# A change to a kernel

A Trainium2 kernel in Tile for eight cores. Each change is traced through the code before it is run; then its result is given, and at the end why.

## The inputs

From the reference program:

~~~python
D_MODEL = 1024
BATCH = 1
SEQ = 512
DEPTH = 1
CTX_LEN = 256
GRID_W = 64
ATTN_HEADS = 8
ATTN_KV_HEADS = 2
ATTN_GROUP = ATTN_HEADS // ATTN_KV_HEADS
HEAD_DIM = 128
ROPE_AXIS_DIM = HEAD_DIM // 2
ROPE_THETA = 10000.0
Q_BLOCK = 128
GDN_HEADS = 8
GDN_DK = 128
GDN_DV = 128
GDN_CHUNK = 64
SHORT_CONV = 3
D_FF = 2816
FFN_CONV = 3
NORM_EPS = 1e-6
ATTN_Q_W = ATTN_HEADS * HEAD_DIM
ATTN_KV_W = ATTN_KV_HEADS * HEAD_DIM
GDN_QK_W = GDN_HEADS * GDN_DK
GDN_V_W = GDN_HEADS * GDN_DV
GDN_CONV_W = 2 * GDN_QK_W + GDN_V_W
IN_SPLITS = (ATTN_KV_W, ATTN_KV_W, GDN_CONV_W, 2 * GDN_HEADS, 2 * GDN_HEADS, ATTN_Q_W, GDN_V_W, 2 * D_MODEL)
CTX_COLS = 2 * ATTN_KV_W + GDN_CONV_W + 4 * GDN_HEADS
IN_COLS = CTX_COLS + ATTN_Q_W + GDN_V_W + 2 * D_MODEL
kernel_name = 'hybrid_gqa_gdn_convffn_prefix_block'
_drawn_inputs = setup_float32
def setup_float32(seed: int = 0) -> dict:
    key = jax.random.key(0)
    ks = jax.random.split(key, 22)
    f32 = jnp.float32
    def dense(k, shape, fan_in, s=1.0):
        return s * (fan_in ** -0.5) * jax.random.normal(k, shape, f32)
    dt = jnp.exp(jax.random.uniform(ks[10], (DEPTH, 2, GDN_HEADS), f32,
                                    minval=math.log(1e-3), maxval=math.log(1e-1)))
    return {
        'x': jax.random.normal(ks[0], (BATCH, SEQ, D_MODEL), f32),
        'c': jax.random.normal(ks[1], (BATCH, D_MODEL), f32),
        'ctx': jax.random.normal(ks[2], (BATCH, CTX_LEN, D_MODEL), f32),
        'c_ctx': jax.random.normal(ks[3], (D_MODEL,), f32),
        'w_mod': dense(ks[4], (DEPTH, D_MODEL, 6 * D_MODEL), D_MODEL, 0.5),
        'b_mod': 0.02 * jax.random.normal(ks[5], (DEPTH, 6 * D_MODEL), f32),
        'w_in': dense(ks[6], (DEPTH, D_MODEL, IN_COLS), D_MODEL),
        'q_norm_w': 1.0 + 0.05 * jax.random.normal(ks[7], (DEPTH, HEAD_DIM), f32),
        'k_norm_w': 1.0 + 0.05 * jax.random.normal(ks[8], (DEPTH, HEAD_DIM), f32),
        'conv_qkv_w': dense(ks[9], (DEPTH, SHORT_CONV, GDN_CONV_W), SHORT_CONV),
        'a_log': jnp.log(jax.random.uniform(ks[11], (DEPTH, 2, GDN_HEADS), f32, minval=1.0, maxval=16.0)),
        'dt_bias': dt + jnp.log(-jnp.expm1(-dt)),
        'gdn_norm_w': 1.0 + 0.05 * jax.random.normal(ks[12], (DEPTH, GDN_DV), f32),
        'w_pa': dense(ks[13], (DEPTH, ATTN_Q_W, D_MODEL), ATTN_Q_W),
        'w_pd': dense(ks[14], (DEPTH, GDN_V_W, D_MODEL), GDN_V_W),
        'w_out': dense(ks[15], (DEPTH, D_MODEL, D_MODEL), D_MODEL),
        'w_up': dense(ks[16], (DEPTH, D_MODEL, 2 * D_FF), D_MODEL),
        'ffn_conv_w': dense(ks[17], (DEPTH, FFN_CONV, 2 * D_FF), FFN_CONV),
        'ffn_conv_b': 0.02 * jax.random.normal(ks[18], (DEPTH, 2 * D_FF), f32),
        'w_down': dense(ks[19], (DEPTH, D_FF, D_MODEL), D_FF),
        'final_norm_w': 1.0 + 0.05 * jax.random.normal(ks[20], (D_MODEL,), f32),
    }
def setup_float32(seed=0):
    import zlib
    import numpy as np
    out = dict(_drawn_inputs(seed))
    spreads = {}
    factors = {'ctx': 5.821,
     'c_ctx': 3.131,
     'b_mod': 2.933,
     'q_norm_w': 8.0,
     'k_norm_w': 8.0,
     'gdn_norm_w': 8.0,
     'ffn_conv_b': 8.0}
    for name, (base, spread) in spreads.items():
        noise = np.random.default_rng([zlib.crc32(name.encode()), seed]).standard_normal(out[name].shape)
        drawn = base * np.exp(spread * noise) if base else spread * noise
        out[name] = jnp.asarray(drawn.astype(out[name].dtype))
    for name, factor in factors.items():
        out[name] = (out[name] * factor).astype(out[name].dtype)
    return out
def setup_inputs():
    return {k: jnp.asarray(v).astype(jnp.bfloat16) for k, v in setup_float32(0).items()}
~~~

## The kernel

This version passes the check below. Parts that the changes do not touch are left out, as marked.

~~~python
import numpy as np
import ml_dtypes
import concourse.bass as bass
from concourse import mybir
BF = mybir.dt.bfloat16
F32 = mybir.dt.float32
ALU = mybir.AluOpType
ACTF = mybir.ActivationFunctionType
AX = mybir.AxisListType
GROUPS = [list(range(8))]
EPS = 1e-6
ARENA = 206 * 1024
def input_shard_spec():
    r = ("core_a", "core_b", "hbm")
    return {
        "a_log": (None, None, r),
        "dt_bias": (None, None, r),
        "w_down": (None, r, None),
    }
def _consts():
    i = np.arange(128)
    ident = np.eye(128)
# ... lines 23 to 28 left out
    for d in range(2):
        col = (i % 2) == d
        tgt = i + (1 if d == 0 else -1)
        blocks.append(ident - ((i[None, :] == tgt[:, None]) & col[:, None]))
    for d in range(2):
        for lv in range(1, 7):
            b = 1 << lv
            cols = i[((i // b) % 2) == d]
            tgt = (cols // b) + (1 if d == 0 else -1)
            blocks.append((i[:, None] == cols[None, :]).astype(np.float64) - ((i[:, None] // b) == tgt[None, :]))
    cb = np.concatenate(blocks, axis=1).astype(ml_dtypes.bfloat16)
    pair = ((i[:, None] % 64) == (i[None, :] % 64)).astype(np.float32)
    n = 512
    rows = n // 64
    rid = np.repeat(np.arange(rows, dtype=np.float32), 64)
    cid = np.tile(np.arange(64, dtype=np.float32), rows)
    inv = (np.float32(10000.0) ** (-np.arange(0, 64, 2, dtype=np.float32) / np.float32(64))).astype(np.float32)
    ang = np.stack([rid[:, None] * inv, cid[:, None] * inv], axis=1)
    cos, sin = np.cos(ang), np.sin(ang)
    C = np.stack([cos, cos], axis=2).reshape(n, 128)
    S = np.stack([-sin, sin], axis=2).reshape(n, 128)
    C = C.reshape(4, 128, 128).transpose(1, 0, 2).reshape(128, 512)
    S = S.reshape(4, 128, 128).transpose(1, 0, 2).reshape(128, 512)
    cf = np.concatenate([pair, C, S], axis=1).astype(np.float32)
    return cb, cf
class Arena:
    def __init__(self, pool, size):
        self.pool, self.size, self.used, self.peak, self.where = pool, size, [], 0, {}
    def tile(self, shape, dt, name, a, b, at=None):
        n = int(np.prod(shape[1:])) * (4 if dt == F32 else 2)
        n = (n + 31) // 32 * 32
        busy = sorted((o, o + m) for o, m, x, y, _ in self.used if not (y < a or x > b))
        off = 0
        if at is not None:
            off = at
            assert all(hi <= off or off + n <= lo for lo, hi in busy), (name, off, n)
        for lo, hi in busy if at is None else ():
            if off + n <= lo:
                break
            off = max(off, hi)
        assert off + n <= self.size, (name, n, off, a, b)
        self.used.append((off, n, a, b, name))
        self.peak = max(self.peak, off + n)
        self.where[name] = off
        return self.pool.tile(list(shape), dt, name=name, offset=off)
def kernel(tc, ins, outs):
    nc = tc.nc
    cb_np, cf_np = _consts()
    cb_d = nc.inline_tensor(cb_np, name="cbconst")
    cf_d = nc.inline_tensor(cf_np, name="cfconst")
    eye_d = nc.inline_tensor(np.eye(8).astype(ml_dtypes.bfloat16), name="eyeconst")
    x = ins["x"][0]
    ctx = ins["ctx"][0]
    w_in = ins["w_in"][0]
    w_mod = ins["w_mod"][0]
    w_up = ins["w_up"][0]
    out = outs[0][0]
    A = nc.scalar
    V = nc.vector
    G = nc.gpsimd
    S = nc.sync
    PE = nc.tensor
    pid = S.partition_id()
    vpid = V.partition_id()
    from contextlib import ExitStack
    with ExitStack() as es:
        sb = es.enter_context(tc.sbuf_pool(name="sb", bufs=1))
        ps = es.enter_context(tc.psum_pool(name="ps", bufs=5))
        pf = es.enter_context(tc.psum_pool(name="pf", bufs=3))
        ar = Arena(sb, ARENA)
        def T(name, shape, dt=BF, st=None, to=None, at=None):
            return ar.tile(shape, dt, name, st, st if to is None else to, at)
        NOSYNC = mybir.DependencyInfo(mybir.DependencyClass.NoSync, mybir.DependencyReason.DATA)
        phase = {"pre": None, "cur": []}
        def table(name):
            pre = A.preload_act_table_set(name)
            for i_ in phase["cur"]:
                tc.add_manual_dep(pre.ins, i_.ins.name, NOSYNC, reason="act table order")
            phase["pre"], phase["cur"] = pre, [pre]
        def act(*a, **k):
            i_ = A.activation(*a, **k)
            tc.add_manual_dep(i_.ins, phase["pre"].ins.name, NOSYNC, reason="act table order")
            phase["cur"].append(i_)
            return i_
        SILU_SET, LNEXP, EXPT = "silu_and_others", "natural_log_exp_and_others", "exp_and_others"
        epsc = {}
        def eps_col(v):
            return epsc[v][:]
        def rpow(out_, in_):
            n = in_.shape[1]
            return G.tensor_tensor(out_, in_, eps_col(-0.5)[0:in_.shape[0]].to_broadcast([in_.shape[0], n]), ALU.pow)
        def rsqrt(out_, in_, scale, eps, st):
            src = T(f"rsq{nc.next_id()}", [128, in_.shape[1]], F32, st, st + 1)
            V.tensor_scalar(src[:], in_, scale, eps, ALU.mult, ALU.add)
            rpow(out_, src[:])
        def sigmoid_tile(out_, in_, tmp):
            act(tmp, in_, ACTF.Exp, scale=-1.0)
            act(tmp, tmp, ACTF.Ln, bias=eps_col(1.0))
            act(out_, tmp, ACTF.Exp, scale=-1.0)
        def PS(shape=(128, 512), dt=F32):
            return ps.tile(list(shape), dt, name="psg", tag="psg")
        def PF(shape=(128, 512), dt=F32):
            return pf.tile(list(shape), dt, name="psf", tag="psf")
        def a2a(dst, src, stream):
            with tc.collective(replica_groups=GROUPS, shared_outs=[dst], sems=1, stream=stream) as cc:
                (rv,) = cc.sems
                inc = cc.remote_dma_broadcast_einops(dst, src, remote_sem=rv, rearrange="R p S f -> S p R f")
                cc.wait_inc(rv, inc, acquire=[dst])
        def ag(dst, src, stream):
            with tc.collective(replica_groups=GROUPS, shared_outs=[dst], sems=1, stream=stream) as cc:
                (rv,) = cc.sems
                inc = cc.remote_dma_broadcast_einops(dst, src, remote_sem=rv, repeat="R p f -> S p R f")
                cc.wait_inc(rv, inc, acquire=[dst])
        rowsc = T("rowsc", [16, 128], BF, 0)
        A.dma_start(out=rowsc[0:8, :], in_=ins["c"][0].rearrange("(a f) -> a f", f=128))
        A.dma_start(out=rowsc[8:16, :], in_=ins["c_ctx"][:].rearrange("(a f) -> a f", f=128))
        cb = T("cb", [128, 256], BF, 0, 9)
        A.dma_start(out=cb[:], in_=cb_d[:, 0:256])
        xt = [T(f"xt{i}", [128, 1024], BF, 0) for i in range(6)]
        XORD = [2, 3, 4, 5, 0, 1]
        def xload(i):
            S.dma_start(out=xt[i][:], in_=ctx[128 * i:128 * i + 128, :] if i < 2 else x[128 * i - 256:128 * i - 128, :])
        for i in XORD[:2]:
            xload(i)
        wm1 = T("wm1", [128, 8, 256], BF, 0)
        S.dma_start(out=wm1[:], in_=w_mod[:, bass.ds(pid * 256, 256)].rearrange("(k p) c -> p k c", p=128))
        for i in XORD[2:]:
            xload(i)
        rowsb = T("rowsb", [48, 128], BF, 0)
        S.dma_start(out=rowsb[:], in_=ins["b_mod"][0].rearrange("(a f) -> a f", f=128))
        rowsw = T("rowsw", [9, 128], BF, 0)
        for j in range(3):
            S.dma_start(out=rowsw[3 * j:3 * j + 3, :],
                        in_=ins["conv_qkv_w"][0][:, bass.ds(pid * 128 + 1024 * j, 128)])
        def wload(name, off, to):
            t = T(name, [128, 8, 128], BF, 0, to)
            i_ = S.dma_start(out=t[:], in_=w_in[:, bass.ds(off, 128)].rearrange("(k p) c -> p k c", p=128))
            if name != "wgk":
                held(i_)
            return t
        wgk = wload("wgk", pid * 128 + 1536, 1)
        hold = []
        def held(i_):
            if hold:
                tc.add_manual_dep(i_.ins, hold[0].ins.name, NOSYNC, reason="load order")
            else:
                hold.append(i_)
            return i_
        wdb32 = T("wdb32", [128, 8, 32], BF, 0, 1)
        held(S.dma_start(out=wdb32[:], in_=w_in[:, 3584:3616].rearrange("(k p) c -> p k c", p=128)))
        oneh = T("oneh", [128, 8], BF, 0, 1)
        held(S.dma_start(out=oneh[:], in_=eye_d[bass.ds(pid, 1), :].partition_broadcast(128)))
        al = T("al", [128, 2], BF, 0, 2)
        held(S.dma_start(out=al[:], in_=ins["a_log"][0].rearrange("a b -> (a b)").partition_broadcast(128)))
        dtb = T("dtb", [128, 2], BF, 0, 2)
        held(S.dma_start(out=dtb[:], in_=ins["dt_bias"][0].rearrange("a b -> (a b)").partition_broadcast(128)))
        wgv = wload("wgv", pid * 128 + 2560, 1)
        cm = T("cm", [128, cb_np.shape[1] - 256], BF, 0, 4)
        held(S.dma_start(out=cm[:], in_=cb_d[:, 256:cb_np.shape[1]]))
        wgq = wload("wgq", pid * 128 + 512, 4)
        wz = wload("wz", pid * 128 + 4640, 4)
        kvh = pid // 4
        waq = wload("waq", pid * 128 + 3616, 4)
        wak = wload("wak", kvh * 128, 4)
        wav = wload("wav", kvh * 128 + 256, 4)
        pairt = T("pairt", [128, 128], F32, 0, 9)
        held(S.dma_start(out=pairt[:], in_=cf_d[:, 0:128]))
        ctabt = T("ctabt", [128, 512], F32, 0, 4)
        held(S.dma_start(out=ctabt[:], in_=cf_d[:, 128:640]))
        stabt = T("stabt", [128, 512], F32, 0, 4)
        held(S.dma_start(out=stabt[:], in_=cf_d[:, 640:1152]))
        qw = T("qw", [128, 128], BF, 0, 4)
        held(S.dma_start(out=qw[:], in_=ins["q_norm_w"][0].partition_broadcast(128)))
        kw = T("kw", [128, 128], BF, 0, 4)
        held(S.dma_start(out=kw[:], in_=ins["k_norm_w"][0].partition_broadcast(128)))
        gnw = T("gnw", [128, 128], BF, 0, 4)
        held(S.dma_start(out=gnw[:], in_=ins["gdn_norm_w"][0].partition_broadcast(128)))
        xs = T("xs", [128, 512], BF, 0, 6)
        for h in range(2):
            held(S.dma_start(out=xs[64 * h:64 * h + 64, :], in_=x[bass.ds(pid * 64, 64), 512 * h:512 * h + 512]))
        wm2 = T("wm2", [128, 8, 512], BF, 0, 4)
        held(S.dma_start(out=wm2[:], in_=w_mod[:, bass.ds(pid * 512 + 2048, 512)].rearrange("(k p) c -> p k c", p=128)))
        rows2 = T("rows2", [8, 352], BF, 0, 6)
        FT = [(0, 128), (128, 128), (256, 96)]
        for gv in range(2):
            held(S.dma_start(out=rows2[4 * gv:4 * gv + 3, :], in_=ins["ffn_conv_w"][0][:, bass.ds(pid * 352 + 2816 * gv, 352)]))
            held(S.dma_start(out=rows2[4 * gv + 3:4 * gv + 4, :], in_=ins["ffn_conv_b"][0:1, bass.ds(pid * 352 + 2816 * gv, 352)]))
        fwb = T("fwb", [128, 512], BF, 0, 9)
        for h in range(2):
            held(S.dma_start(out=fwb[64 * h:64 * h + 64, :],
                        in_=ins["final_norm_w"][512 * h:512 * h + 512].partition_broadcast(64)))
        def bigload(name, src, a, b, at=None):
            t = T(name, [128, 8, 1024], BF, a, b, at)
            held(S.dma_start(out=t[:], in_=src.rearrange("(k p) c -> p k c", p=128)))
            return t
        ident = cb[:, 0:128]
        ones = cb[:, 128:256]
        tri = [cm[:, 0:128], cm[:, 128:256]]
        strict = [cm[:, 256:384], cm[:, 384:512]]
        mask0 = [cm[:, 512:640], cm[:, 640:768]]
        def lvmask(d, lv):
            o = 768 + (d * 6 + lv - 1) * 64
            return cm[:, o:o + 64]
        pair = pairt[:]
        ctab = ctabt[:]
        stab = stabt[:]
        for v in (EPS, 1.0, 128 * EPS, -0.5):
            t = T(f"eps{len(epsc)}", [128, 1], F32, 0, 9)
            V.memset(t[:], v)
            epsc[v] = t
        xkl = T("xkl", [128, 514], BF, 0, 2)
        xkc = T("xkc", [128, 258], BF, 0, 2)
        xvl = T("xvl", [128, 514], BF, 0, 2)
        xvc = T("xvc", [128, 258], BF, 0, 2)
        xql = T("xql", [128, 514], BF, 0, 4)
        for t, n in ((xkl, 512), (xvl, 512), (xql, 512), (xkc, 256), (xvc, 256)):
            G.memset(t[:, 0:1], 0.0)
            G.memset(t[:, n + 1:n + 2], 0.0)
        def transp(out_ap, in_ap):
            PE.transpose(out_ap, in_ap, ident)
        table(LNEXP)
        c_ps = PS((128, 16), BF)
        PE.transpose(c_ps[:], rowsc[:], ident[0:16, 0:16])
        cT = T("cT", [128, 16], BF, 0, 5)
        csg = T("csg", [128, 16], F32, 0)
        sigmoid_tile(csg[:], c_ps[:], csg[:])
        V.tensor_tensor(cT[:], csg[:], c_ps[:], ALU.mult)
        cT2 = cT[:].rearrange("p (v k) -> p v k", v=2)
        m1_ps = PF((128, 4))
        for j in range(2):
            for k in range(8):
                PE.matmul(m1_ps[:, 2 * j:2 * j + 2], wm1[:, k, 128 * j:128 * j + 128], cT2[:, :, k],
                          start=(k == 0), stop=(k == 7))
        m1s = T("m1s", [128, 4], F32, 0)
        m1s_w = V.tensor_copy(m1s[:], m1_ps[:])
        m1a = T("m1a", [128, 8, 4], F32, 0)
        ag(m1a[:], m1s[:], "m1")
        SYNC = mybir.DependencyInfo(mybir.DependencyClass.Sync, mybir.DependencyReason.DATA)
        tc.add_manual_dep(hold[0].ins, m1s_w.ins.name, SYNC, reason="the modulation gather goes first")
        sq = T("sqjunk", [128, 1024], BF, 0)
        sqb = T("sqjunkb", [128, 1024], BF, 0)
        sqa = T("sqjunka", [128, 512], BF, 0, 9)
        ssx = T("ssx", [128, 6], F32, 0)
        rx = T("rx", [128, 6], F32, 0)
        ssh = T("ssh", [128, 1], F32, 0)
        xl_ps = [PS((128, 2, 512), BF) for _ in range(4)]
        xc_ps = [PS((128, 4, 256), BF), PF((128, 4, 256), BF)]
        for n_, i in enumerate(XORD):
            if n_ == 5:
                A.activation(sqb[:, 0:512], xt[i][:, 0:512], ACTF.Square, accum_out=ssx[:, i:i + 1])
                V.scalar_tensor_tensor(sq[:, 0:512], xt[i][:, 512:1024], 1.0, xt[i][:, 512:1024], ALU.mult, ALU.mult, accum_out=ssh[:])
                V.tensor_tensor(ssx[:, i:i + 1], ssx[:, i:i + 1], ssh[:], ALU.add)
            elif n_ % 2 == 0:
                A.activation(sqb[:], xt[i][:], ACTF.Square, accum_out=ssx[:, i:i + 1])
            else:
                V.scalar_tensor_tensor(sq[:], xt[i][:], 1.0, xt[i][:], ALU.mult, ALU.mult, accum_out=ssx[:, i:i + 1])
            rsqrt(rx[:, i:i + 1], ssx[:, i:i + 1], 1.0 / 1024, EPS, 0)
            V.tensor_scalar(xt[i][:], xt[i][:], rx[:, i:i + 1], None, ALU.mult)
            for k in range(8):
                if i >= 2:
                    o_ = xl_ps[k // 2][:, k % 2, 128 * i - 256:128 * i - 128]
                else:
                    o_ = xc_ps[k // 4][:, k % 4, 128 * i:128 * i + 128]
                xt_w = PE.transpose(o_, xt[i][:, 128 * k:128 * k + 128], ident)
        yt_c = []
        Yt = [T(f"Y{d}", [128, 6, 6, 128], BF, 0, 3) for d in range(2)]
        for d in range(2):
            yt_c.append(G.tensor_copy(Yt[d][:].rearrange("p l u f -> p (l u) f"), ident.unsqueeze(1).to_broadcast([128, 36, 128])))
        hT = T("hT", [128, 8, 768], BF, 0, 4)
        sm_ps = PF((128, 64), BF)
        PE.transpose(sm_ps[:, 0:48], rowsb[:], ident[0:48, 0:48])
        smT = T("smT", [128, 48], F32, 0, 5)
        V.tensor_copy(smT[:], sm_ps[:, 0:48])
        mod1 = T("mod1", [128, 16, 2], F32, 0)
        V.tensor_tensor(mod1[:], m1a[:].rearrange("p r (j v) -> p (r j) v", j=2),
                        smT[:, 0:16].unsqueeze(2).to_broadcast([128, 16, 2]), ALU.add)
        V.tensor_scalar(mod1[:, 8:16, :], mod1[:, 8:16, :], 1.0, None, ALU.add)
        for q in range(4):
            for k in (2 * q, 2 * q + 1):
                o_, i_ = hT[:, k, 256:768], xl_ps[q][:, k % 2, :]
                if q % 2 == 0:
                    V.tensor_scalar(o_, i_, mod1[:, 8 + k, 0:1], mod1[:, k, 0:1], ALU.mult, ALU.add)
                else:
                    A.activation(o_, i_, ACTF.Identity, bias=mod1[:, k, 0:1], scale=mod1[:, 8 + k, 0:1])
        for k in range(8):
            o_, i_ = hT[:, k, 0:256], xc_ps[k // 4][:, k % 4, :]
            if k < 4:
                A.activation(o_, i_, ACTF.Identity, bias=mod1[:, k, 1:2], scale=mod1[:, 8 + k, 1:2])
            else:
                ht_w = V.tensor_scalar(o_, i_, mod1[:, 8 + k, 1:2], mod1[:, k, 1:2], ALU.mult, ALU.add)
        cw_ps = PF((128, 16), BF)
        PE.transpose(cw_ps[:, 0:9], rowsw[:], ident[0:9, 0:9])
        cwT = T("cwT", [128, 9], F32, 0, 2)
        V.tensor_copy(cwT[:], cw_ps[:, 0:9])
        dg = T("dg", [128, 9, 128], BF, 0, 4)
        for j in (3, 4, 5, 6, 7, 8, 0, 1, 2):
            i_ = V.tensor_scalar(dg[:, j, :], ident, cwT[:, j:j + 1], 0.5, ALU.mult, ALU.mult)
            tc.add_manual_dep(i_.ins, ht_w.ins.name, NOSYNC, reason="after the modulation")
        for i_ in yt_c:
            tc.add_manual_dep(i_.ins, xt_w.ins.name, NOSYNC, reason="after the norm")
        wdb = T("wdb", [128, 8, 4], BF, 0, 1)
        wdbt = T("wdbt", [128, 8, 4, 8], BF, 0, 1)
        G.tensor_tensor(wdbt[:].rearrange("p k g h -> p (k g) h"), wdb32[:].rearrange("p k (g h) -> p (k g) h", h=8),
                        oneh[:].unsqueeze(1).to_broadcast([128, 32, 8]), ALU.mult)
        with nc.allow_low_precision(reason="one-hot selection"):
            V.tensor_reduce(wdb[:], wdbt[:], AX.X, ALU.add)
        db_ps = PF((128, 24))
        for i in range(6):
            for k in range(8):
                PE.matmul(db_ps[:, 4 * i:4 * i + 4], hT[:, k, 128 * i:128 * i + 128], wdb[:, k, :],
                          start=(k == 0), stop=(k == 7))
        def proj_col(w, tok0, n):
            t = PS((128, n))
            for k in range(8):
                PE.matmul(t[:], w[:, k, :], hT[:, k, tok0:tok0 + n], start=(k == 0), stop=(k == 7))
            return t
        V.tensor_copy(xkl[:, 1:513], proj_col(wgk, 256, 512)[:])
        A.copy(xkc[:, 1:257], proj_col(wgk, 0, 256)[:])
        db3 = db_ps[:].rearrange("p (c g) -> p g c", g=4)
        sp = T("sp", [128, 2, 6], F32, 1, 2)
        la = T("la", [128, 2, 6], BF, 1, 4)
        beta = T("beta", [128, 2, 6], F32, 1, 4)
        nega = T("nega", [128, 2], F32, 1, 2)
        dav = T("dav", [128, 2, 6], F32, 1, 2)
        dan = T("dan", [128, 2, 6], F32, 1, 2)
        dtf = T("dtf", [128, 2], F32, 1, 2)
        alf = T("alf", [128, 2], F32, 1, 2)
        for i_ in (V.tensor_copy(dtf[:], dtb[:]), V.tensor_copy(alf[:], al[:])):
            tc.add_manual_dep(i_.ins, ht_w.ins.name, NOSYNC, reason="after the modulation")
        for d in range(2):
            V.tensor_scalar(dav[:, d, :], db3[:, 2 + d, :], dtf[:, d:d + 1], None, ALU.add)
        V.tensor_scalar(dan[:], dav[:], -1.0, None, ALU.mult)
        V.tensor_tensor(dan[:], dan[:], dav[:], ALU.min)
        act(sp[:], dan[:], ACTF.Exp)
        act(sp[:], sp[:], ACTF.Ln, bias=eps_col(1.0))
        V.scalar_tensor_tensor(sp[:], dav[:], 0.0, sp[:], ALU.max, ALU.add)
        act(nega[:], alf[:], ACTF.Exp)
        for d in range(2):
            V.tensor_scalar(la[:, d, :], sp[:, d, :], nega[:, d:d + 1], -1.0, ALU.mult, ALU.mult)
        lbeta = T("lbeta", [128, 2, 6], F32, 1, 2)
        act(lbeta[:], db3[:, 0:2, :], ACTF.Exp, scale=-1.0)
        act(lbeta[:], lbeta[:], ACTF.Ln, bias=eps_col(1.0))
        act(beta[:], lbeta[:], ACTF.Exp, scale=-1.0)
        HALF = [[0, 1, 2], [3, 4, 5]]
        table(EXPT)
        def conv_tok(xl, xc, j0, chunks):
            t = PS((128, len(chunks), 128))
            for n_, c in enumerate(chunks):
                src, o = (xc, c * 128) if c < 2 else (xl, (c - 2) * 128)
                for j in range(3):
                    PE.matmul(t[:, n_, :], src[:, o + j:o + j + 128], dg[:, j0 + j, :], start=(j == 0), stop=(j == 2))
            return t
        kraw = T("kraw", [128, 6, 128], BF, 1, 4)
        vv = T("vv", [128, 6, 128], BF, 1, 4)
        ssk = T("ssk", [128, 8], F32, 1, 4)
        rk2 = T("rk2", [128, 6], F32, 1, 4)
        khT = T("khT", [128, 6, 128], BF, 1, 4)
        kkb = T("kkb", [128, 6, 128], BF, 1, 3)
        kj = T("kj", [128, 128], BF, 1)
        tnh = T("tnh", [128, 6, 128], F32, 1)
        def silu_conv(dst, xl, xc, j0, chunks):
            y = conv_tok(xl, xc, j0, chunks)
            a, b = chunks[0], chunks[-1] + 1
            act(tnh[:, a:b, :], y[:], ACTF.Tanh)
            V.scalar_tensor_tensor(dst[:, a:b, :], tnh[:, a:b, :], 1.0, y[:], ALU.add, ALU.mult)
        for chunks in HALF:
            silu_conv(kraw, xkl, xkc, 3, chunks)
        for g, chunks in enumerate(HALF):
            a, b = chunks[0], chunks[-1] + 1
            tp = PS((128, 3, 128), BF)
            for n_, c in enumerate(chunks):
                transp(tp[:, n_, :], kraw[:, c, :])
            V.tensor_copy(khT[:, a:b, :], tp[:])
            for c in chunks:
                V.scalar_tensor_tensor(kj[:], kraw[:, c, :], 1.0, kraw[:, c, :], ALU.mult, ALU.mult, accum_out=ssk[:, c:c + 1])
            V.tensor_scalar(ssk[:, a:b], ssk[:, a:b], EPS, None, ALU.add)
            V.reciprocal(rk2[:, a:b], ssk[:, a:b])
            t = PS((128, 3, 128))
            for n_, c in enumerate(chunks):
                PE.matmul(t[:, n_, :], khT[:, c, :], khT[:, c, :], start=True, stop=True)
            for n_, c in enumerate(chunks):
                V.tensor_scalar(kkb[:, c, :], t[:, n_, :], rk2[:, c:c + 1], None, ALU.mult)
        HALF = [[0, 1, 2], [3, 4, 5]]
# ... lines 412 to 438 left out
        STR = [(0, 0), (1, 0), (0, 3), (1, 3)]
        def half(ap, lv, sel):
            return ap.rearrange("p (m two b) -> p m two b", two=2, b=1 << lv)[:, :, sel, :]
        def halfu(ap, lv, sel):
            return ap.rearrange("p u (m two b) -> p u m two b", two=2, b=1 << lv)[:, :, :, sel, :]
        A.copy(xvl[:, 1:513], proj_col(wgv, 256, 512)[:])
        A.copy(xvc[:, 1:257], proj_col(wgv, 0, 256)[:])
        for chunks in HALF:
            silu_conv(vv, xvl, xvc, 6, chunks)
        TB = [T(f"TB{s}", [128, 2, 3, 128], BF, 2, 4) for s in range(4)]
        Tm = [TB[s][:, 0, :, :] for s in range(4)]
        TT = [TB[s][:, 1, :, :] for s in range(4)]
        def TTc(d, c):
            return TT[d + 2 * (c // 3)][:, c % 3, :]
        def both(s, lv, sc):
            ap = TB[s][:]
            b = 1 << lv
            return bass.AP(ap.tensor, ap.offset + sc * b,
                           [list(ap.ap[0]), [384 + (1 - 2 * sc) * b, 2], [2 * b, 192 // b], [1, b]])
        ATI = [T(f"ATI{s}", [128, 3, 128], BF, 2, 3) for s in range(4)]
        for s, (d, u0) in enumerate(STR):
            V.tensor_tensor(ATI[s][:], decb[d][:, u0:u0 + 3, :], kkb[:, u0:u0 + 3, :], ALU.mult)
            V.tensor_tensor(ATI[s][:], ATI[s][:], ident.unsqueeze(1).to_broadcast([128, 3, 128]), ALU.add)
            V.tensor_tensor(TT[s], ATI[s][:], mask0[d].unsqueeze(1).to_broadcast([128, 3, 128]), ALU.mult)
            yp = PS((128, 3, 128))
# ... lines 464 to 466 left out
        Q = [PS((128, 2, 3, 64)) for s in range(4)]
        for lv in range(1, 7):
# ... lines 469 to 483 left out
            for s, (d, u0) in enumerate(STR):
                if lv < 6:
                    A.copy(both(s, lv, d), Q[s][:].rearrange("p w u (m b) -> p w (u m) b", b=b))
                else:
                    inv_end = A.copy(halfu(TT[s], lv, 1 - d), Q[s][:, 1, :, :].rearrange("p u (m b) -> p u m b", b=b))
        A.copy(xql[:, 1:513], proj_col(wgq, 256, 512)[:])
# ... lines 490 to 500 left out
        act(qsg[:], qps[:], ACTF.Tanh)
        V.scalar_tensor_tensor(qT[:], qsg[:], 1.0, qps[:], ALU.add, ALU.mult)
        rk = T("rk", [128, 6], F32, 2, 4)
        nk = T("nk", [128, 6], F32, 2, 4)
        rpow(rk[:], ssk[:, 0:6])
        V.tensor_tensor(nk[:], rk[:], ssk[:, 0:6], ALU.mult)
        brk = T("brk", [128, 2, 6], F32, 2, 4)
# ... lines 508 to 528 left out
        e3 = T("e3", [128, 4], F32, 2, 6)
        V.tensor_scalar(e3[:], qss[:], EPS, 128.0 * 128.0 * EPS, ALU.add, ALU.mult)
        pT = [T(f"pT{d}", [128, 512], BF, 3, 4) for d in range(2)]
        t = PS((128, 4, 128))
# ... lines 533 to 539 left out
        UW = [T(f"UW{d}", [128, 6, 256], BF, 4) for d in range(2)]
        ORD = [[0, 1, 2, 3, 4, 5], [1, 0, 5, 4, 3, 2]]
        for pr in range(3):
            for d in range(2):
# ... lines 544 to 548 left out
                for n_, c in enumerate(cs):
                    if d == 0 and pr < 2:
                        V.tensor_scalar(UW[d][:, c, :], xp[:, n_, :], brk[:, d, c:c + 1], None, ALU.mult)
                    else:
                        A.mul(UW[d][:, c, :], xp[:, n_, :], brk[:, d, c:c + 1])
        MT = [T(f"MT{d}", [128, 6, 128], BF, 4) for d in range(2)]
# ... lines 555 to 563 left out
        for step in range(5):
            for d in range(2):
# ... lines 566 to 571 left out
                if d == 0:
                    V.tensor_copy(s_new[:], sp_[:])
                else:
                    A.copy(s_new[:], sp_[:])
                st[d][step + 1] = s_new
# ... lines 577 to 589 left out
        def proj_tok(w, i, po):
            for k in range(8):
                PE.matmul(po, hT[:, k, 128 * i:128 * i + 128], w[:, k, :], start=(k == 0), stop=(k == 7))
        wgate = [bigload(f"wgate{g}", w_in[:, 5664 + 1024 * g:6688 + 1024 * g], 1, 4) for g in range(2)]
        wpa = bigload("wpa", ins["w_pa"][0], 3, 6)
        wpd = bigload("wpd", ins["w_pd"][0], 4, 6)
        fa = T("fa", [128, 4, 128], F32, 3, 5)
        fb = T("fb", [128, 4, 128], F32, 3, 5)
        fc = T("fc", [128, 4, 128], F32, 3, 5)
        flat = lambda t: t[:].rearrange("p a b -> p (a b)")
        def rms_scaled(po, n, xn, w, mul, name):
            ss = T(name + "ss", [128, n], F32, 3, 5)
            r = T(name + "r", [128, n], F32, 3, 5)
            for a in range(n):
                A.activation(sqa[:, 0:128], po[:, a, :], ACTF.Square, accum_out=ss[:, a:a + 1])
            rsqrt(r[:], ss[:], 1.0 / mul, 128 * EPS / mul, 3)
            for a in range(n):
                V.scalar_tensor_tensor(xn[:, a, :], po[:, a, :], r[:, a:a + 1], w[:], ALU.mult, ALU.mult)
        def rope(xn, a_, b_, o_):
            G.tensor_tensor(a_[:], xn[:], ctab.rearrange("p (l f) -> p l f", l=4), ALU.mult)
            for h in range(2):
                V.tensor_tensor(b_[:].rearrange("p l (a h f) -> p (l a) h f", a=2, h=2)[:, :, h, :],
                                xn[:].rearrange("p l (a h f) -> p (l a) h f", a=2, h=2)[:, :, 1 - h, :],
                                stab.rearrange("p (l a h f) -> p (l a) h f", l=4, a=2, h=2)[:, :, h, :], ALU.mult)
            V.tensor_tensor(o_[:], a_[:], b_[:], ALU.add)
        qpz = PF((128, 4, 128))
        for l in range(4):
# ... lines 617 to 648 left out
        def half_mm(po, lhs, w):
            for k in range(8):
                for h in range(2):
                    PE.matmul(po[64 * h:64 * h + 64, :], lhs(k), w[:, k, 512 * h:512 * h + 512], start=(k == 0), stop=(k == 7))
        gt_ = []
        for g in range(2):
            t = PF()
            half_mm(t, lambda k: hsT[:, k, :], wgate[g])
            gt = T(f"gt{g}", [128, 512], F32, 3, 6)
            act(gt[:], t[:], ACTF.Tanh, scale=0.5)
            gt_.append(gt)
        wo = bigload("wo", ins["w_out"][0], 5, 6, ar.where["wgate0"])
        wup = []
        for gv in range(2):
            t = T(f"wup{gv}", [128, 8, 352], BF, 5, 7, ar.where["wgate1"] + 5632 * gv)
            S.dma_start(out=t[:], in_=w_up[:, bass.ds(pid * 352 + 2816 * gv, 352)].rearrange("(k p) c -> p k c", p=128))
            wup.append(t)
        wdn = T("wdn", [128, 3, 1024], BF, 5, 8)
        wd = ins["w_down"][0]
        S.dma_start(out=wdn[:, 0:2, :], in_=wd[0:256, :].rearrange("(k p) c -> p k c", p=128))
        S.dma_start(out=wdn[0:96, 2, :], in_=wd[256:352, :])
        gz = T("gz", [128, 4, 128], BF, 3, 6)
        zp = PF((128, 4, 128))
        for l in range(4):
            proj_tok(wz, 2 + l, zp[:, l, :])
        act(fa[:], zp[:], ACTF.Tanh, scale=0.5)
        V.scalar_tensor_tensor(fa[:], fa[:], 1.0, zp[:], ALU.add, ALU.mult)
        G.tensor_tensor(gz[:], fa[:], gnw[:].unsqueeze(1).to_broadcast([128, 4, 128]), ALU.mult)
        av = T("av", [128, 6, 128], BF, 3, 5)
# ... lines 678 to 683 left out
        for j in range(4):
            for k in range(8):
                mm = PE.matmul(m2_ps[:, j:j + 1], wm2[:, k, 128 * j:128 * j + 128], cT[:, k:k + 1], start=(k == 0), stop=(k == 7))
                if j + k == 0:
                    tc.add_manual_dep(mm.ins, inv_end.ins.name, NOSYNC, reason="after the inversion")
# ... lines 689 to 692 left out
        mod2 = T("mod2", [128, 32], F32, 3, 8)
        V.tensor_tensor(mod2[:], m2a[:].rearrange("p r j -> p (r j)"), smT[:, 16:48], ALU.add)
        V.tensor_scalar(mod2[:, 16:24], mod2[:, 16:24], 1.0, None, ALU.add)
        modb = T("modb", [128, 8], BF, 3, 5)
        V.tensor_copy(modb[:], mod2[:, 0:8])
# ... lines 698 to 707 left out
        for l in range(4):
# ... lines 709 to 714 left out
            for g in range(2):
                sc_ = PS((128, 384))
                PE.matmul(sc_[:], aqT[:, l, :], akf[:, 384 * g:384 * g + 384], start=True, stop=True)
                V.tensor_reduce(nm2[:, g:g + 1], sc_[:], AX.X, ALU.max)
                scs.append(sc_)
            V.tensor_reduce(nm[:], nm2[:], AX.X, ALU.max, negate=True)
            for g in range(2):
                act(pm[:, 384 * g:384 * g + 384], scs[g][:], ACTF.Exp, bias=nm[:], accum_out=sm2[:, g:g + 1])
            V.tensor_reduce(sm[:], sm2[:], AX.X, ALU.add)
            V.reciprocal(sm[:], sm[:])
            V.tensor_scalar(pm[:], pm[:], sm[:], None, ALU.mult)
# ... lines 726 to 728 left out
            if l % 2 == 0:
                A.copy(PTt[:, :, 128 * l:128 * l + 128], tp[:])
            else:
                V.tensor_copy(PTt[:, :, 128 * l:128 * l + 128], tp[:])
        aop = PF()
# ... lines 734 to 739 left out
        for k in range(8):
            (V if k < 5 else G).tensor_tensor(wo[:, k, :], wo[:, k, :], gb[:], ALU.mult)
        def pair_rstd(src, name, stg):
            s_ = T(name + "s", [128, 1], F32, stg)
            r_ = T(name + "r", [128, 1], F32, stg)
            A.activation(sqa[:, 0:512], src, ACTF.Square, accum_out=s_[:])
            pp = PS((128, 1))
            PE.matmul(pp[:], pair, s_[:], start=True, stop=True)
            rsqrt(r_[:], pp[:], 1.0 / 1024, EPS, stg)
            return r_
        yap = PF()
        half_mm(yap, lambda k: aall[:, k, :], wpa)
        ya = T("ya", [128, 512], F32, 4, 6)
        V.scalar_tensor_tensor(ya[:], gt_[0][:], 1.0, yap[:], ALU.add, ALU.mult)
        sso = T("sso", [128, 4], F32, 5)
        fo = T("fo", [128, 4], F32, 5)
        for l in range(4):
            A.activation(sqa[:, 0:128], op[:, l, :], ACTF.Square, accum_out=sso[:, l:l + 1])
        V.tensor_tensor(fo[:], sso[:], e3[:], ALU.add)
        V.tensor_scalar(fo[:], fo[:], 4.0 / 128, None, ALU.mult)
        rpow(fo[:], fo[:])
        go = T("go", [128, 4, 128], BF, 5)
        for l in range(4):
# ... lines 763 to 772 left out
        yd = T("yd", [128, 512], F32, 6)
        V.scalar_tensor_tensor(yd[:], gt_[1][:], 1.0, ydp[:], ALU.add, ALU.mult)
        yy = T("yy", [128, 512], BF, 6)
        V.tensor_tensor(yy[:], yd[:], ya[:], ALU.add)
        tp = PS((128, 4, 128), BF)
        for j in range(4):
# ... lines 779 to 794 left out
        for g in range(2):
# ... lines 796 to 799 left out
            for h in range(2):
                for n_ in range(2):
                    m = 4 * h + 2 * g + n_
                    if g == 0:
                        V.tensor_scalar(h2s[:, m, :], tp[:, n_, 64 * h:64 * h + 64], mod2[:, 16 + m:17 + m], mod2[:, 8 + m:9 + m], ALU.mult, ALU.add)
                    else:
                        act(h2s[:, m, :], tp[:, n_, 64 * h:64 * h + 64], ACTF.Identity, bias=mod2[:, 8 + m:9 + m], scale=mod2[:, 16 + m:17 + m])
        V.tensor_copy(x1h[:], wop[:])
        V.tensor_tensor(x1l[:], wop[:], x1h[:], ALU.subtract)
# ... lines 809 to 819 left out
        for a, (o, n) in enumerate(FT):
            cv = []
            for gv in range(2):
# ... lines 823 to 827 left out
                t = T(f"cv{gv}{a}", [128, 512], F32, 7)
                A.activation(t[0:n, :], up[0:n, :], ACTF.Identity, bias=w_(3), scale=w_(1))
                V.scalar_tensor_tensor(t[0:n, 1:512], up[0:n, 0:511], w_(0), t[0:n, 1:512], ALU.mult, ALU.add)
                V.scalar_tensor_tensor(t[0:n, 0:511], up[0:n, 1:512], w_(2), t[0:n, 0:511], ALU.mult, ALU.add)
                cv.append(t)
            sg = T(f"sg{a}", [128, 512], F32, 7)
            act(sg[0:n, :], cv[0][0:n, :], ACTF.Silu)
# ... lines 835 to 837 left out
        for pc in range(2):
            for q in range(4):
                dps[pc].append(PS() if pc == 0 or q == 3 else PF())
        for a, (o, n) in enumerate(FT):
            for pc in range(2):
                for q, m in enumerate(msl[pc]):
                    PE.matmul(dps[pc][q][:], wdn[0:n, a, 128 * m:128 * m + 128], actT[0:n, a, :], start=(a == 0), stop=(a == 2))
        for pc in range(2):
            src = T(f"fs{pc}", [128, 8, 4, 64], BF, 8)
            dst = T(f"fd{pc}", [128, 8, 4, 64], BF, 8)
            for q, m in enumerate(msl[pc]):
                g2c = mod2[:, 24 + m:25 + m]
                dpv = dps[pc][q][:].rearrange("p (s t) -> p s t", s=8)
                if q % 2 == 0:
                    V.tensor_scalar(src[:, :, q, :], dpv, g2c, None, ALU.mult)
                else:
                    A.mul(src[:, :, q, :], dpv, g2c)
            a2a(dst[:].rearrange("p r m t -> p r (m t)"), src[:].rearrange("p r m t -> p r (m t)"), f"rs{pc}")
            dsts.append(dst)
        fin = PS()
        for pc in range(2):
# ... lines 859 to 878 left out
~~~

## The check

Each version is built for the chip and then run in the instruction-level simulator with its race detector on. The run must end, and the outputs must be finite and agree with the reference within bounds. A version can fail by a data race, a semaphore race, a deadlock, NaN or inf, wrong values, a read of memory that it has not written, or a refusal by the build. The simulator fills memory that was never written with NaN and refuses most reads of bytes that still belong to an earlier tile. Tile gives a tile its slot at its first write; tiles of one tag take their slots in the order in which the code first writes them, while other ready work may be reordered; a deadlock over slots is found when the kernel is built.

## Change 1, to the kernel above

~~~diff
--- before.py
+++ after.py
@@ -117,10 +117,12 @@
         def rpow(out_, in_):
             n = in_.shape[1]
             return G.tensor_tensor(out_, in_, eps_col(-0.5)[0:in_.shape[0]].to_broadcast([in_.shape[0], n]), ALU.pow)
+        def chain(*ins_):
+            for a_, b_ in zip(ins_, ins_[1:]):
+                tc.add_manual_dep(b_.ins, a_.ins.name, NOSYNC, reason="engine order")
         def rsqrt(out_, in_, scale, eps, st):
             src = T(f"rsq{nc.next_id()}", [128, in_.shape[1]], F32, st, st + 1)
-            V.tensor_scalar(src[:], in_, scale, eps, ALU.mult, ALU.add)
-            rpow(out_, src[:])
+            return V.tensor_scalar(src[:], in_, scale, eps, ALU.mult, ALU.add), rpow(out_, src[:])
         def sigmoid_tile(out_, in_, tmp):
             act(tmp, in_, ACTF.Exp, scale=-1.0)
             act(tmp, tmp, ACTF.Ln, bias=eps_col(1.0))
@@ -152,14 +154,14 @@
             xload(i)
         wm1 = T("wm1", [128, 8, 256], BF, 0)
         S.dma_start(out=wm1[:], in_=w_mod[:, bass.ds(pid * 256, 256)].rearrange("(k p) c -> p k c", p=128))
-        for i in XORD[2:]:
-            xload(i)
         rowsb = T("rowsb", [48, 128], BF, 0)
         S.dma_start(out=rowsb[:], in_=ins["b_mod"][0].rearrange("(a f) -> a f", f=128))
         rowsw = T("rowsw", [9, 128], BF, 0)
         for j in range(3):
             S.dma_start(out=rowsw[3 * j:3 * j + 3, :],
                         in_=ins["conv_qkv_w"][0][:, bass.ds(pid * 128 + 1024 * j, 128)])
+        for i in XORD[2:]:
+            xload(i)
         def wload(name, off, to):
             t = T(name, [128, 8, 128], BF, 0, to)
             i_ = S.dma_start(out=t[:], in_=w_in[:, bass.ds(off, 128)].rearrange("(k p) c -> p k c", p=128))
@@ -252,7 +254,7 @@
         cT = T("cT", [128, 16], BF, 0, 5)
         csg = T("csg", [128, 16], F32, 0)
         sigmoid_tile(csg[:], c_ps[:], csg[:])
-        V.tensor_tensor(cT[:], csg[:], c_ps[:], ALU.mult)
+        cT_w = V.tensor_tensor(cT[:], csg[:], c_ps[:], ALU.mult)
         cT2 = cT[:].rearrange("p (v k) -> p v k", v=2)
         m1_ps = PF((128, 4))
         for j in range(2):
@@ -273,17 +275,26 @@
         ssh = T("ssh", [128, 1], F32, 0)
         xl_ps = [PS((128, 2, 512), BF) for _ in range(4)]
         xc_ps = [PS((128, 4, 256), BF), PF((128, 4, 256), BF)]
+        vq, pq = [], []
         for n_, i in enumerate(XORD):
             if n_ == 5:
                 A.activation(sqb[:, 0:512], xt[i][:, 0:512], ACTF.Square, accum_out=ssx[:, i:i + 1])
-                V.scalar_tensor_tensor(sq[:, 0:512], xt[i][:, 512:1024], 1.0, xt[i][:, 512:1024], ALU.mult, ALU.mult, accum_out=ssh[:])
-                V.tensor_tensor(ssx[:, i:i + 1], ssx[:, i:i + 1], ssh[:], ALU.add)
-            elif n_ % 2 == 0:
+                vq.append(V.scalar_tensor_tensor(sq[:, 0:512], xt[i][:, 512:1024], 1.0, xt[i][:, 512:1024], ALU.mult, ALU.mult, accum_out=ssh[:]))
+                vq.append(V.tensor_tensor(ssx[:, i:i + 1], ssx[:, i:i + 1], ssh[:], ALU.add))
+            elif n_ == 1:
+                vq.insert(0, V.scalar_tensor_tensor(sq[:], xt[i][:], 1.0, xt[i][:], ALU.mult, ALU.mult, accum_out=ssx[:, i:i + 1]))
+            else:
                 A.activation(sqb[:], xt[i][:], ACTF.Square, accum_out=ssx[:, i:i + 1])
-            else:
-                V.scalar_tensor_tensor(sq[:], xt[i][:], 1.0, xt[i][:], ALU.mult, ALU.mult, accum_out=ssx[:, i:i + 1])
-            rsqrt(rx[:, i:i + 1], ssx[:, i:i + 1], 1.0 / 1024, EPS, 0)
-            V.tensor_scalar(xt[i][:], xt[i][:], rx[:, i:i + 1], None, ALU.mult)
+            v_, p_ = rsqrt(rx[:, i:i + 1], ssx[:, i:i + 1], 1.0 / 1024, EPS, 0)
+            vq.append(v_)
+            pq.append(p_)
+            if n_ == 1:
+                vq.append(cT_w)
+                vq.append(vq.pop(-4))
+            sc_w = V.tensor_scalar(xt[i][:], xt[i][:], rx[:, i:i + 1], None, ALU.mult)
+            vq.append(sc_w)
+            if n_ == 1:
+                vq.append(m1s_w)
             for k in range(8):
                 if i >= 2:
                     o_ = xl_ps[k // 2][:, k % 2, 128 * i - 256:128 * i - 128]
@@ -298,11 +309,12 @@
         sm_ps = PF((128, 64), BF)
         PE.transpose(sm_ps[:, 0:48], rowsb[:], ident[0:48, 0:48])
         smT = T("smT", [128, 48], F32, 0, 5)
-        V.tensor_copy(smT[:], sm_ps[:, 0:48])
+        vq.append(V.tensor_copy(smT[:], sm_ps[:, 0:48]))
         mod1 = T("mod1", [128, 16, 2], F32, 0)
-        V.tensor_tensor(mod1[:], m1a[:].rearrange("p r (j v) -> p (r j) v", j=2),
+        mod1_w = V.tensor_tensor(mod1[:], m1a[:].rearrange("p r (j v) -> p (r j) v", j=2),
                         smT[:, 0:16].unsqueeze(2).to_broadcast([128, 16, 2]), ALU.add)
         V.tensor_scalar(mod1[:, 8:16, :], mod1[:, 8:16, :], 1.0, None, ALU.add)
+        chain(*vq, mod1_w)
         for q in range(4):
             for k in (2 * q, 2 * q + 1):
                 o_, i_ = hT[:, k, 256:768], xl_ps[q][:, k % 2, :]
@@ -324,14 +336,13 @@
         for j in (3, 4, 5, 6, 7, 8, 0, 1, 2):
             i_ = V.tensor_scalar(dg[:, j, :], ident, cwT[:, j:j + 1], 0.5, ALU.mult, ALU.mult)
             tc.add_manual_dep(i_.ins, ht_w.ins.name, NOSYNC, reason="after the modulation")
-        for i_ in yt_c:
-            tc.add_manual_dep(i_.ins, xt_w.ins.name, NOSYNC, reason="after the norm")
         wdb = T("wdb", [128, 8, 4], BF, 0, 1)
         wdbt = T("wdbt", [128, 8, 4, 8], BF, 0, 1)
-        G.tensor_tensor(wdbt[:].rearrange("p k g h -> p (k g) h"), wdb32[:].rearrange("p k (g h) -> p (k g) h", h=8),
+        wdbt_w = G.tensor_tensor(wdbt[:].rearrange("p k g h -> p (k g) h"), wdb32[:].rearrange("p k (g h) -> p (k g) h", h=8),
                         oneh[:].unsqueeze(1).to_broadcast([128, 32, 8]), ALU.mult)
         with nc.allow_low_precision(reason="one-hot selection"):
-            V.tensor_reduce(wdb[:], wdbt[:], AX.X, ALU.add)
+            chain(ht_w, V.tensor_reduce(wdb[:], wdbt[:], AX.X, ALU.add))
+        chain(*pq, wdbt_w, *yt_c)
         db_ps = PF((128, 24))
         for i in range(6):
             for k in range(8):
~~~

### Trace

1. The diff, hunk by hunk.
 - Hunk 1: adds `chain(*ins_)`, which makes NoSync edges. `rsqrt` now returns the pair (V instruction, G instruction); its `rsq…` tile is unchanged.
 - Hunk 2: moves the loads of `rowsb` and `rowsw` ahead of `for i in XORD[2:]: xload(i)`, all on queue S.
 - Hunk 3: names `cT_w`, the V product that reads `csg` and PSUM `c_ps` (tag psg) and writes `cT`.
 - Hunk 4: builds lists `vq` and `pq` in the norm loop. The square of `n_ == 3` moves from V (`sq`) to A (`sqb`). `ssx`, `rx`, `xt[i]` keep their indices.
 - Hunk 5: appends the `smT` copy, names `mod1_w`, and calls `chain(*vq, mod1_w)`.
 - Hunk 6: drops the edges from `xt_w` to `yt_c`, names `wdbt_w`, chains `ht_w` to the reduce, and chains `pq`, `wdbt_w`, `yt_c`.

2. Hunk 1, direction of an edge. `chain` calls `tc.add_manual_dep(b_.ins, a_.ins.name, NOSYNC, ...)` for neighbours a, b. In the kept `act`, `tc.add_manual_dep(i_.ins, phase["pre"].ins.name, NOSYNC, ...)` places an activation behind its table load. The first argument is therefore the later instruction, so in a chain each element follows the one to its left. An edge onto an instruction traced later is not new: `hold[0]` gets an edge on `m1s_w`, which is traced after it.

3. Hunk 1, the returned pair. `return V.tensor_scalar(src[:], ...), rpow(out_, src[:])` is evaluated left to right, so `src` is still written on V before G reads it. The G operands are `src`, an `eps_col` broadcast and an SBUF output, none in PSUM. Other callers, `rms_scaled` and `pair_rstd`, ignore the result. Legal, with the data flow v → `src` → p → `rx` intact.

4. Hunk 2. Could a reader of `rowsb` or `rowsw` see bytes too early? The readers are the transposes into `sm_ps` and `cw_ps`, and the loads write the same named tiles; Tile tracks the write and the read. The three `rowsw` loads cover rows 0:3, 3:6 and 6:9, all nine rows that are transposed. `xload` for positions 2 to 5 still runs before its norm trips. Moving an issue on S changes time only.

5. Hunk 4, the moved square. For `n_ = 3`, `i = 5`, A now writes `sqb[:]` and `accum_out=ssx[:, 5:6]`. `sqb` is [128, 1024] and A already overwrites it in trips 0, 2 and 4. The tile `sq` is now written by V in trips 1 and 5 only. `ssx[:, 5:6]` has one writer and its reader is the V half of `rsqrt`, so no column loses its writer.

6. Hunk 4, the list in trip 0 (`i = 2`). `n_` is neither 5 nor 1, so the square goes to A and appends nothing. `rsqrt` gives v0 and p0; then `vq.append(v_)` and `vq.append(sc_w)` leave `vq = [v0, sc0]`, `pq = [p0]`. Here sc0 is `V.tensor_scalar(xt[i][:], xt[i][:], rx[:, i:i + 1], ...)`, so it reads the column that p0 writes.

7. Trip 1 (`i = 3`). `vq.insert(0, ...)` puts the square q1 in front: `[q1, v0, sc0]`. `vq.append(v_)` gives `[q1, v0, sc0, v1]`. `vq.append(cT_w)` gives five elements, `[q1, v0, sc0, v1, cT_w]`. Which element does `vq.pop(-4)` take? Of five, index -4 is index 1, namely v0; sc0 sits at -3. After `vq.append(vq.pop(-4))` the list reads `[q1, sc0, v1, cT_w, v0]`. The appends of sc1 and `m1s_w` follow: `[q1, sc0, v1, cT_w, v0, sc1, m1s_w]`.

8. Trip 2 (`i = 4`) appends v2, sc2; trip 3 v3, sc3; trip 4 v4, sc4. Trip 5 (`i = 1`) appends the half square, the add into `ssx`, v5 and sc5. Nothing touches the front of the list again. Then the `smT` copy comes, and `chain(*vq, mod1_w)` turns the whole list into edges.

9. Do the edges of the front agree with the data? The chain gives v1 after sc0, `cT_w` after v1, v0 after `cT_w`. So v0 must come after sc0. By data, v0 writes the `rsq` tile of trip 0; p0 reads it and writes `rx[:, 2:3]`; sc0 reads `rx[:, 2:3]`. So sc0 must come after p0 and p0 after v0. The ring is v0 → p0 → sc0 → v1 → `cT_w` → v0.

10. Could any of those links be absent? The data links are same-tile read-after-write dependences that Tile records for every instruction. No other instruction writes `rx[:, 2:3]` or that `rsq` tile, whose name is made fresh by `nc.next_id()`. The three chain links join V instructions and stand unconditionally in the list. NoSync takes away a semaphore, not the order: on one V queue, the scheduler would have to place sc0 ahead of v0, while p0 on G stays without its input. The Trainium skill's VectorE queue is strict FIFO (tensor engine page), so hardware would not turn the pair round either.

11. The rest of the list, checked for a second ring. `m1s_w` follows sc1; the gather `ag(m1a[:], m1s[:], "m1")` and the held loads follow it, and q1, v1 and sc1 need none of these. `mod1_w` at the end needs the gather and the `smT` copy, both earlier. No further ring arises there.

12. PSUM slots. Tag psg has five slots: `c_ps`, four of `xl_ps`, then `xc_ps[0]`, which reuses the slot of `c_ps` after `cT_w`, its last reader. Its first write is in trip 4, behind `cT_w` in the list, so the slots alone block nothing. Tag psf has three: `m1_ps`, `xc_ps[1]`, `sm_ps`; `cw_ps` takes the slot that `m1s_w` frees.

13. Hunk 6. The G chain p0..p5, `wdbt_w`, `yt_c` matches the data: `wdbt_w` needs `wdb32` and `oneh`, held behind `m1s_w`, which needs only p0 and p1 indirectly. `yt_c` writes `Yt` from `ident`, and any later reader is tracked. The reduce behind `ht_w` reads `wdbt`, and nothing before `ht_w` needs `wdb`. The removed edges were ordering only. The lines between 390 and 590 that are left out do not bear on this.

14. Weighing. The only fault found is the ring of step 9. It involves no timing, core id or value, so it is there on every schedule, at the first norm tile and before any output. No instruction of the ring can be placed first, so the expected failure is a deadlock, probably found while the build orders the instructions.

Verdict before the run: it deadlocks (chance of passing: 3 in 100).

### Result

The version deadlocked.

~~~text
concourse.bass_interp.DeadlockException: Deadlock detected!
Core 0, ins I-135, InstDMACopy from kernel.py::180 deadlocked waiting for instruction I-231, InstTensorCopy from kernel.py::265 to complete in instruction I-135
Core 0, ins I-137, InstDMACopy from kernel.py::182 deadlocked waiting for instruction I-135, InstDMACopy from kernel.py::180 to start in instruction I-137
Core 0, ins I-139, InstDMACopy from kernel.py::184 deadlocked waiting for instruction I-135, InstDMACopy from kernel.py::180 to start in instruction I-139
Core 0, ins I-141, InstDMACopy from kernel.py::186 deadlocked waiting for instruction I-135, InstDMACopy from kernel.py::180 to start in instruction I-141
Core 0, ins I-143, InstDMACopy from kernel.py::167 deadlocked waiting for instruction I-135, InstDMACopy from kernel.py::180 to start in instruction I-143
Core 0, ins I-143, InstDMACopy from kernel.py::167 deadlocked waiting for instruction I-137, InstDMACopy from kernel.py::182 to start in instruction I-143
Core 0, ins I-145, InstDMACopy from kernel.py::189 deadlocked waiting for instruction I-135, InstDMACopy from kernel.py::180 to start in instruction I-145
Core 0, ins I-147, InstDMACopy from kernel.py::167 deadlocked waiting for instruction I-143, InstDMACopy from kernel.py::167 to start in instruction I-147
Core 0, ins I-147, InstDMACopy from kernel.py::167 deadlocked waiting for instruction I-135, InstDMACopy from kernel.py::180 to start in instruction I-147
Core 0, ins I-149, InstDMACopy from kernel.py::167 deadlocked waiting for instruction I-135, InstDMACopy from kernels/tile
~~~

## Trying a fix

Step 9 found it. In the printed part of the cut message, I-135, the `wdb32` load, waits for I-231, the copy `m1s_w`, queued behind that ring; the other loads wait behind I-135. `vq.pop(-4)` must instead move sc0, at index -3, leaving v0 ahead.

~~~diff
--- before.py
+++ after.py
@@ -291,5 +291,5 @@
             if n_ == 1:
                 vq.append(cT_w)
-                vq.append(vq.pop(-4))
+                vq.append(vq.pop(-3))
             sc_w = V.tensor_scalar(xt[i][:], xt[i][:], rx[:, i:i + 1], None, ALU.mult)
             vq.append(sc_w)
~~~

The front becomes `[q1, v0, v1, cT_w, sc0, sc1, m1s_w]`. v0 now needs only its square and q1, so p0 can follow and release sc0. `cT_w` needs the sigmoid, not a scaled tile, and the matmuls before `m1s_w` need only `cT` and `wm1`. No tile or byte is added. The remaining risk is a second ring through the Pool chain or the gather, hidden by the first; none shows in the printed lines. Chance of passing: 92 in 100.

The patched version passed the check.

The run confirms that sending sc0, not v0, behind `cT_w` lets the version pass, and shows no second fault; the patched version was not run on a chip. The patch cures the fault for the check: the ring is gone, and the rest of the change stays, though no run tested its other hunks alone. It gives up no part. Deleting `vq.append(vq.pop(-4))` would by the code also break the ring, but would lose the reordering; that was not run.

## Why change 1 failed

The rule that decides the case comes from the code: in `tc.add_manual_dep(b_.ins, a_.ins.name, ...)` each element of `chain(*vq, mod1_w)` waits for the one on its left. A path of such NoSync edges must therefore not run against a data dependence, even one that passes through another engine. Here the path runs from sc0 through v1 and `cT_w` to v0, and no single edge of it contradicts the data. Before the change these V instructions had no such list, and only the recorded data dependences bound v0 to sc0.

On a chip. The build stops while the instructions are being ordered, so no program exists and nothing reaches a chip.

The trace in hindsight. The forecast was right. Step 7 decided it, with steps 2, 3 and 9 supplying the direction of an edge and the link from v0 to sc0 through the power on GPSIMD. The result agrees with a build that keeps the contradictory NoSync edges, though the printed part of the message names neither v0 nor sc0. Steps 11 and 12, on other rings and on slots, agree with the patched version, which keeps the entries `cT_w` and `m1s_w`, the rest of the chain and the same PSUM tags, and passes. The ring rests on printed lines only; step 13 set the left-out lines aside.

To carry over. When a change adds manual order edges, write out the whole order that they give, at each edit if a list is built with `insert` and `pop`. Then check that no instruction stands ahead of one whose result it needs. Check pairs that are not neighbours too, and results that pass through another engine.
